# A change to a kernel

A Trainium2 kernel in Tile. Each change is traced through the code before it is run; then its result is given, and at the end why.

## The inputs

From the reference program:

~~~python
D_MODEL = 2048
BATCH = 1
SEQ = 256
DEPTH = 2
N_MIXERS = 4
N_HEADS = 16
HEAD_DIM = D_MODEL // N_HEADS
ROPE_THETA = 500000.0
ROPE_FRACTION = 4
Q_BLOCK = 128
RMS_EPS = 1e-6
FFN_HIDDEN = ((8 * D_MODEL + 3 * 256 - 1) // (3 * 256)) * 256
MLA_Q_LORA = D_MODEL // 4
MLA_KV_LORA = D_MODEL // 4
MLA_NOPE = HEAD_DIM
MLA_ROPE = HEAD_DIM // 2
MLA_V = HEAD_DIM
IDX_HEADS = 16
IDX_DIM = 64
IDX_TOPK = 256
DIFF_HEADS = N_HEADS
DIFF_DIM = HEAD_DIM // 2
POS_OFFSET_MAX = 1024
kernel_name = 'hybrid_mla_dsa_diff_fox_trunk'
~~~

The reference program's inputs, by name, type and shape:

~~~text
x: float32 [1, 256, 2048]
c: float32 [1, 2048]
positions: int32 [1, 256]
ln_mix_g: float32 [2, 2048]
ln_ffn_g: float32 [2, 2048]
ada_w: float32 [2, 2048, 12288]
ada_b: float32 [2, 12288]
ffn_w_gate_up: float32 [2, 2048, 11264]
ffn_w_down: float32 [2, 5632, 2048]
mla_w_in: float32 [1, 2048, 1088]
mla_q_a_g: float32 [1, 512]
mla_kv_a_g: float32 [1, 512]
mla_w_q_b: float32 [1, 512, 3072]
mla_w_kv_b: float32 [1, 512, 4096]
mla_q_g: float32 [1, 192]
mla_k_g: float32 [1, 192]
mla_w_out: float32 [1, 2048, 2048]
dsa_w_in: float32 [1, 2048, 7248]
dsa_q_g: float32 [1, 128]
dsa_k_g: float32 [1, 128]
dsa_idx_k_g: float32 [1, 64]
dsa_w_out: float32 [1, 2048, 2048]
diff_w_in: float32 [0, 2048, 6144]
diff_q_g: float32 [0, 64]
diff_k_g: float32 [0, 64]
diff_lambda_q1: float32 [0, 64]
diff_lambda_k1: float32 [0, 64]
diff_lambda_q2: float32 [0, 64]
diff_lambda_k2: float32 [0, 64]
diff_subln_g: float32 [0, 128]
diff_w_out: float32 [0, 2048, 2048]
fox_w_in: float32 [0, 2048, 8208]
fox_b_f: float32 [0, 16]
fox_q_g: float32 [0, 128]
fox_k_g: float32 [0, 128]
fox_w_out: float32 [0, 2048, 2048]
~~~

## The kernel

This version passes the check below. Parts that the changes do not touch are left out, as marked.

~~~python
# ... lines 1 to 5 stand in the diff
from concourse._compat import with_exitstack
from concourse.masks import make_identity
F32 = mybir.dt.float32
F32R = mybir.dt.float32r
I32 = mybir.dt.int32
AF = mybir.ActivationFunctionType
ALU = mybir.AluOpType
AX = mybir.AxisListType
P = 128
T = 256
D = 2048
NK = D // P
HID = 5632
NH = 16
EPS = 1e-6
THETA = 500000.0
# ... lines 22 to 28 stand in the diff
HFA = 1
NHP = HP
LATED = 2
LATE = 2
CHUNKS = ((0, 4), (4, 4), (8, 4), (12, 4))
SHARE = {(k, j): (1, 3, 5) for k in (0, 4, 8, 12) for j in (0, 1)}
STEPS = 4
# ... lines 36 to 41 stand in the diff
    x_in, c_in, pos_in, ln_mix, ln_ffn, ada_w, ada_b, w_gu, w_dn,
    m_in, m_qag, m_kvag, m_qb, m_kvb, m_qg, m_kg, m_out,
    d_in, d_qg, d_kg, d_ikg, d_out, out,
):
# ... lines 46 to 58 stand in the diff
        return f"{s}_{uid[0]}"
    def misc():
# ... lines 61 to 73 stand in the diff
    S.activation(condT, pc[:, 0:16], AF.Silu)
    vrows = const.tile([P, P], F32, name="vrows")
    G.memset(vrows, 0.0)
    vT = const.tile([P, P], F32, name="vT")
    lnT = {("mix", 0): 0, ("mix", 1): 16, ("ffn", 0): 32, ("ffn", 1): 48}
    qagT, kvagT = vT[:, 64:68], vT[:, 68:72]
    gq_m = const.tile([P, 1], F32, name="gq_m")
    gq_d = const.tile([P, 1], F32, name="gq_d")
    def load_vectors():
        r0 = 0
        for ap, n in ((ln_mix.rearrange("l (k p) -> (l k) p", p=P), 32),
                      (ln_ffn.rearrange("l (k p) -> (l k) p", p=P), 32),
# ... lines 86 to 92 stand in the diff
        V.tensor_copy(vT, pv[:, 0:P])
        V.tensor_tensor(gq_m, vT[:, 72:73], vT[:, 73:74], op=ALU.mult)
        V.tensor_tensor(gq_d, vT[:, 74:75], vT[:, 75:76], op=ALU.mult)
        V.memset(gq_d[0:32, :], 1.0)
    cmask = const.tile([P, 384], F32, name="cmask")
    G.memset(cmask, 0.0)
    G.affine_select(cmask[:, 0:128], cmask[:, 0:128], pattern=[[-1, 128]],
                    compare_op=ALU.is_ge, fill=NEG, base=0, channel_multiplier=1)
    G.affine_select(cmask[:, 128:384], cmask[:, 128:384], pattern=[[-1, 256]],
                    compare_op=ALU.is_ge, fill=NEG, base=128, channel_multiplier=1)
    xs = [const.tile([P, D], F32, name=f"x{tt}") for tt in range(2)]
    ssq = const.tile([P, 2, 4], F32, name="ssq")
    ada_src = ["oT"]
    def raw_tile():
        return wp.tile([P, 1024], F32, tag="raw", name=nm("raw"), bufs=5)
    def ada_raw():
# ... lines 109 to 151 stand in the diff
                if t in pe:
                    PE.matmul(row[0:1, 0:w], condT[:, k:k + 1], raw[:, kk, :],
# ... lines 154 to 160 stand in the diff
        finish(acc)
    def ada_cols(layer, sec, which, kind, c0, pe=(), w=512):
        key = (layer, which, kind)
        if key not in aT:
            aT[key] = const.tile([P, NK], F32, name=nm("modT"))
        dst = aT[key]
        def finish(acc):
            n = w // P
            k0 = c0 // P
            if TRF(layer, which, k0):
                tot = st.tile([P, 8], F32, tag="tot", name=nm("tot"))[:, 0:n]
                for j0 in range(0, n, 4):
                    ps = misc()
                    for j in range(4):
                        PE.transpose(ps[:, j * P:(j + 1) * P], acc[:, (j0 + j) * P:(j0 + j + 1) * P], ident)
                    V.tensor_reduce(tot[:, j0:j0 + 4], ps.rearrange("p (j c) -> p j c", j=4), op=ALU.add, axis=AX.X)
            else:
                tot = misc()[:, 0:n]
                for j in range(n):
                    PE.matmul(tot[:, j:j + 1], acc[:, j * P:(j + 1) * P], ones[:, 0:1], start=True, stop=True)
            if kind == "a":
                l0 = lnT[(which, layer)] + k0
                V.scalar_tensor_tensor(dst[:, k0:k0 + n], tot, 1.0, vT[:, l0:l0 + n], op0=ALU.add, op1=ALU.mult)
            else:
                V.tensor_copy(dst[:, k0:k0 + n], tot)
        return ada_tiles(layer, sec * D + c0, w, finish, pe)
    def ada_gate(layer, sec, q, split=True):
        def finish(acc):
            t = sb.tile([P, 512], F32, tag="gB", name=nm("gB"), bufs=4)
            ps = misc()
            if split:
                w = wp.tile([P, 1024], F32R, tag="whi", name=nm("gsplit"))
                S.activation(w[:, 0:512], acc, AF.Copy)
                V.tensor_tensor(w[:, 512:1024], acc, w[:, 0:512].bitcast(F32), op=ALU.subtract)
                PE.matmul(ps, ones_r, w[:, 0:512], start=True, stop=False)
                PE.matmul(ps, ones_r, w[:, 512:1024], start=False, stop=True)
            else:
                PE.matmul(ps, ones, acc, start=True, stop=True)
            S.activation(t, ps, AF.Copy)
            gB[(layer, sec, q)] = t
        return ada_tiles(layer, sec * D + q * 512, 512, finish)
    class Stream:
        def __init__(self):
            self.jobs, self.rate, self.credit = [], 0.0, 0.0
        def start(self, jobs, rate):
            self.jobs, self.rate, self.credit = list(jobs), rate, 0.0
        def step(self):
            while self.jobs:
                try:
                    next(self.jobs[0])
                    return True
                except StopIteration:
                    self.jobs.pop(0)
            return False
        def tick(self):
            self.credit += self.rate
            while self.credit >= 1.0:
                self.credit -= 1.0
                self.step()
        def drain(self):
            while self.step():
                pass
    ada = Stream()
    def gate_jobs(layer, sec):
        return [ada_gate(layer, sec, q, (layer, sec) in SPLITG) for q in range(4)]
    def col_jobs(layer, sec, which, kind):
        return [ada_cols(layer, sec, which, kind, g * 512) for g in range(4)]
    def rstd(v, n, scale, out_ap):
        h = st.tile([P, 16], F32, tag="rs_h", name=nm("rs_h"))[:, 0:n]
        t = st.tile([P, 16], I32, tag="rs_t", name=nm("rs_t"))[:, 0:n]
        g = st.tile([P, 16], F32, tag="rs_g", name=nm("rs_g"))[:, 0:n]
        p = st.tile([P, 16], F32, tag="rs_p", name=nm("rs_p"))[:, 0:n]
        V.tensor_scalar(h, v, scale * 0.5, EPS * 0.5, op0=ALU.mult, op1=ALU.add)
        V.tensor_scalar(t, h.bitcast(I32), 1, None, op0=ALU.logical_shift_right)
        V.tensor_scalar(t, t, -1.0, float(0x5EF759DF - 2 ** 31), op0=ALU.mult, op1=ALU.add)
        y = t.bitcast(F32)
        V.tensor_tensor(g, y, y, op=ALU.mult)
        V.tensor_tensor(g, g, h, op=ALU.mult)
        V.scalar_tensor_tensor(y, g, -1.50088, y, op0=ALU.add, op1=ALU.mult)
        V.tensor_tensor(g, y, y, op=ALU.mult)
        V.tensor_tensor(g, g, h, op=ALU.mult)
# ... lines 242 to 248 stand in the diff
    def mm3(ps, xh, xl, wh, wl, start, stop):
        PE.matmul(ps, xh, wh, start=start, stop=False)
        PE.matmul(ps, xh, wl, start=False, stop=False)
        PE.matmul(ps, xl, wh, start=False, stop=stop)
    def act_get(tiles, k):
        return tiles[k // 4][0][:, k % 4, :], tiles[k // 4][1][:, k % 4, :]
    def project(acts, src, r0, c0, w=512, nk=NK, late=0):
        banks = [accbank(), accbank()]
        rest = []
        def products(k, ws, tt):
            for kk in range(2):
                ah, al = act_get(acts, k + kk)
                s = slice(tt * P, (tt + 1) * P)
                mm3(banks[tt][:, 0:w], ah[:, s], al[:, s], ws[0][:, kk, :], ws[1][:, kk, :],
                    k + kk == 0, k + kk == nk - 1)
        for k in range(0, nk, 2):
            ws = wload(src[r0 + k * P:r0 + (k + 2) * P, c0:c0 + w], 2, w)
            ada.tick()
            if k >= nk - 2 * late:
                products(k, ws, 0)
                rest.append((k, ws))
                continue
            for kk in range(2):
                ah, al = act_get(acts, k + kk)
                for tt in range(2):
                    s = slice(tt * P, (tt + 1) * P)
                    mm3(banks[tt][:, 0:w], ah[:, s], al[:, s], ws[0][:, kk, :], ws[1][:, kk, :],
                        k + kk == 0, k + kk == nk - 1)
        for k, ws in rest:
            products(k, ws, 1)
        return banks
# ... lines 280 to 293 stand in the diff
        xn = []
        for tt in range(2):
            t = sb.tile([P, 512], F32, tag="xn", name=nm("xn"), bufs=4)
            xv = xs[tt][:, g * 512 + j0 * P:g * 512 + j1 * P]
            if xn_act:
                S.activation(t[:, j0 * P:j1 * P], xv, AF.Copy, scale=r[:, tt:tt + 1])
            else:
                V.tensor_scalar(t[:, j0 * P:j1 * P], xv, r[:, tt:tt + 1], None, op0=ALU.mult)
            xn.append(t)
        for j in range(j0, j1, 2):
            ps = misc()
            for jj in range(2):
                for tt in range(2):
                    PE.transpose(ps[:, jj * T + tt * P:jj * T + (tt + 1) * P],
                                 xn[tt][:, (j + jj) * P:(j + jj + 1) * P], ident)
            for jj in range(2):
                k = g * 4 + j + jj
                pp = ps[:, jj * T:(jj + 1) * T]
                S.activation(hi[:, j + jj, :], pp, AF.Identity, scale=at[:, k:k + 1], bias=bt[:, k:k + 1])
                hf = sb.tile([P, T], F32, tag="hf", name=nm("hf"))
                if k % hf_act or hf_act == 1:
                    S.activation(hf, pp, AF.Identity, scale=at[:, k:k + 1], bias=bt[:, k:k + 1])
                else:
                    V.tensor_scalar(hf, pp, at[:, k:k + 1], bt[:, k:k + 1], op0=ALU.mult, op1=ALU.add)
                V.tensor_tensor(lo[:, j + jj, :], hf, hi[:, j + jj, :].bitcast(F32), op=ALU.subtract)
        return hi, lo
    def residual(ps, tt, nb, layer, sec, stats, final=False):
        y = sb.tile([P, 512], F32, tag="xn", name=nm("y"), bufs=4)
        g = gB[(layer, sec, nb)]
        xb = xs[tt][:, nb * 512:(nb + 1) * 512]
# ... lines 324 to 330 stand in the diff
            sumsq(xb, 512, ssq[:, tt, nb:nb + 1])
    gbc = const.tile([P, 256], F32, name="gbc")
    cs = const.tile([P, 2, 2, 32], F32, name="cs")
# ... lines 334 to 351 stand in the diff
        ang = sb.tile([P, 2, 32], F32, tag="hf", name="ang")
        for tt in range(2):
            V.tensor_scalar(ang[:, tt, :], invf, pos_f[:, tt:tt + 1], None, op0=ALU.mult)
        TWO_PI = 2.0 * math.pi
# ... lines 356 to 359 left out
        for i, shift in enumerate((math.pi / 2, 0.0)):
            u = sb.tile([P, 2, 32], F32, tag="ropet", name=nm("rr_u"))
            n = sb.tile([P, 2, 32], F32, tag="ropet", name=nm("rr_n"))
            V.tensor_scalar(n, ang, 1.0 / TWO_PI, shift / TWO_PI, op0=ALU.mult, op1=ALU.add)
            V.tensor_scalar(n, n, MAGIC, None, op0=ALU.add)
            V.tensor_scalar(n, n, -MAGIC, None, op0=ALU.add)
            V.scalar_tensor_tensor(u, n, -c1, ang, op0=ALU.mult, op1=ALU.add)
            V.scalar_tensor_tensor(u, n, -c2, u, op0=ALU.mult, op1=ALU.add)
            V.scalar_tensor_tensor(u, n, -c3, u, op0=ALU.mult, op1=ALU.add)
            if shift:
                V.tensor_scalar(u, u, shift, None, op0=ALU.add)
            V.tensor_scalar(u, u, -3.1415925, 3.1415925, op0=ALU.max, op1=ALU.min)
            S.activation(cs[:, i], u, AF.Sin)
    def rope_table(name, half, gcol):
        a = const.tile([P, 2, 2 * half], F32, name=name + "A")
        b = const.tile([P, 2, 2 * half], F32, name=name + "B")
        step = 32 // half
        for tt in range(2):
            cc, ss = cos[:, tt, ::step], sin[:, tt, ::step]
            if gcol is None:
# ... lines 380 to 390 left out
    def rope(src, dst, tab, tt, half, nh):
        a, b = tab
        w = 2 * half
        t = sb.tile([P, 128], F32, tag="ropet", name=nm("ropet"))
        t = t[:, 0:nh * w].rearrange("p (h d) -> p h d", h=nh)
        ab = a[:, tt:tt + 1, :].to_broadcast([P, nh, w])
        b1 = b[:, tt:tt + 1, 0:half].to_broadcast([P, nh, half])
        b2 = b[:, tt:tt + 1, half:w].to_broadcast([P, nh, half])
        V.tensor_tensor(t[:, :, 0:half], src[:, :, half:w], b1, op=ALU.mult)
        V.tensor_tensor(t[:, :, half:w], src[:, :, 0:half], b2, op=ALU.mult)
        V.tensor_tensor(dst[:, :, 0:w], src[:, :, 0:w], ab, op=ALU.mult)
        V.tensor_tensor(dst[:, :, 0:w], dst[:, :, 0:w], t, op=ALU.add)
    def rope2(src, dst, tab, half, nh):
        a, b = tab
        w = 2 * half
        t = sb.tile([P, 2, nh, w], F32, tag="ropet2", name=nm("ropet2"), bufs=1)
        ab = a.unsqueeze(2).to_broadcast([P, 2, nh, w])
        bb = b.unsqueeze(2).to_broadcast([P, 2, nh, w])
        V.tensor_tensor(t[:, :, :, 0:half], src[:, :, :, half:w], bb[:, :, :, 0:half], op=ALU.mult)
        V.tensor_tensor(t[:, :, :, half:w], src[:, :, :, 0:half], bb[:, :, :, half:w], op=ALU.mult)
# ... lines 411 to 428 left out
        V.tensor_tensor(mx, mx, nsc, op=ALU.mult)
# ... lines 430 to 448 left out
        V.tensor_tensor(o_lo, po, o_hi.bitcast(F32), op=ALU.subtract)
    def out_proj(oT, src, layer):
        for nb in range(4):
            banks = project(oT, src, 0, nb * 512, late=LATE if nb == 3 else 0)
            for tt in range(2):
                residual(banks[tt], tt, nb, layer, 2, True)
    def ffn(layer, acts, final, first=None):
        gu, dn = w_gu[layer], w_dn[layer]
        for part, groups in enumerate(((0, 1, 2, 3), (4, 5, 6, 7), (8, 9, 10))):
            gT = []
            for j in groups:
                bg, bu = first if first and j == 0 else (project(acts, gu, 0, j * 512), None)
                sg = []
                for tt in range(2):
                    t = sb.tile([P, 512], F32, tag="xn", name=nm("sg"), bufs=4)
                    S.activation(t, bg[tt], AF.Silu)
                    sg.append(t)
                if bu is None:
                    bu = project(acts, gu, 0, HID + j * 512)
                hi, lo = pair_tiles("oT")
                for tt in range(2):
                    V.tensor_tensor(sg[tt], bu[tt], sg[tt], op=ALU.mult)
                    ps = misc()
                    for i in range(4):
                        PE.transpose(ps[:, i * P:(i + 1) * P], sg[tt][:, i * P:(i + 1) * P], ident)
                    pv = ps.rearrange("p (c t) -> p c t", c=4)
                    s = slice(tt * P, (tt + 1) * P)
                    S.activation(hi[:, :, s], pv, AF.Copy)
                    V.tensor_tensor(lo[:, :, s], pv, hi[:, :, s].bitcast(F32), op=ALU.subtract)
                gT.append((hi, lo))
            if part == 0:
                yield
            last = part == 2
            for nb in range(4):
                banks = project(gT, dn, groups[0] * 512, nb * 512, nk=4 * len(groups),
                                late=LATED if last and nb == 3 else 0)
                for tt in range(2):
                    residual(banks[tt], tt, nb, layer, 5, last, final=last and final)
# ... lines 487 to 489 left out
    def w_in_tile(kp, c0):
        return wload(m_in[kp * 2 * P:(kp + 1) * 2 * P, c0:c0 + 512], 2, 512)
# ... lines 492 to 503 left out
            mm3(tailb[:, 0:T], w[0][:, kk, :], w[1][:, kk, :], act[0][:, k % 4, :], act[1][:, k % 4, :],
                k == 0, k == NK - 1)
    def chunk_ada(k0, n):
        for ji, (sec, kind) in enumerate(((1, "a"), (0, "b"))):
# ... lines 508 to 514 stand in the diff
    for i, _ in enumerate(work[0]):
        if i == VEC_AT:
            load_vectors()
        if i == X_AT:
            load_x()
        if i == ROT_AT:
            build_rotary()
    r = norm_stats()
    for ci, (k0, n) in enumerate(CHUNKS):
# ... lines 524 to 526 left out
        nxt = work[ci + 1] if ci + 1 < len(work) else iter(())
        tiles = [(kp, banks, c0) for kp in range(k0 // 2, (k0 + n) // 2) for banks, c0 in ((cqb, 0), (ckb, 512))]
        if k0 + n == NK:
            tiles.sort(key=lambda t: t[2])
        for kp, banks, c0 in tiles:
            w = w_in_tile(kp, c0)
            for _ in range(STEPS):
# ... lines 534 to 536 left out
        for _ in nxt:
            pass
    def ffn0_cols(g, w=512):
        return [ada_cols(0, 4, "ffn", "a", g * 512, (), w),
                ada_cols(0, 3, "ffn", "b", g * 512, (), w)]
    ada.start(gate_jobs(0, 2) + ffn0_cols(0, 1024) + ffn0_cols(2), 1.0)
    ada_src[0] = "hT"
    ones_r = const.tile([P, P], F32R, name="ones_r")
# ... lines 545 to 551 stand in the diff
            for tt in range(2):
                sumsq(banks[tt], 512, v[:, tt:tt + 1])
            rstd(v, 2, 1.0 / 512, r)
            hi, lo = pair_tiles("hT")
            cn = []
            for tt in range(2):
                t = sb.tile([P, 512], F32, tag="xn", name=nm("xn"), bufs=4)
                S.activation(t, banks[tt], AF.Copy, scale=r[:, tt:tt + 1])
                cn.append(t)
            for j in range(0, 4, 2):
                ps = misc()
                for jj in range(2):
                    for tt in range(2):
                        PE.transpose(ps[:, jj * T + tt * P:jj * T + (tt + 1) * P],
                                     cn[tt][:, (j + jj) * P:(j + jj + 1) * P], ident)
                for jj in range(2):
                    pp, g = ps[:, jj * T:(jj + 1) * T], gT[:, j + jj:j + jj + 1]
                    S.activation(hi[:, j + jj, :], pp, AF.Copy, scale=g)
# ... lines 570 to 574 left out
        tail_sb = sb.tile([P, T], F32, tag="hf", name="tail_m")
        S.activation(tail_sb, tailb[:, 0:T], AF.Copy)
        pk = misc()
        for tt in range(2):
            PE.transpose(pk[:, tt * P:(tt + 1) * P], tail_sb[:, tt * P:(tt + 1) * P], ident)
        kpe = const.tile([P, 2, 64], F32, name="kpe")
        kpe_ss = const.tile([P, 2], F32, name="kpe_ss")
        for tt in range(2):
            src = pk[:, tt * P + 64:(tt + 1) * P]
            sumsq(src, 64, kpe_ss[:, tt:tt + 1])
            rope(src.rearrange("p (h d) -> p h d", h=1), kpe[:, tt:tt + 1, :], tabk, tt, 32, 1)
    msc = const.tile([P, 2, 1], F32, name="msc")
    dsc = const.tile([P, 2, 1], F32, name="dsc")
    for i, sgn in enumerate((1.0, -1.0)):
        G.memset(msc[:, i, :], sgn * 192 ** -0.5)
        G.memset(dsc[:, i, :], sgn * 128 ** -0.5)
    oT = []
    for hp in range(8):
        if hp % 2 == 0:
            oT.append(pair_tiles("oT"))
# ... lines 595 to 601 stand in the diff
            q_r = sb.tile([P, 2, 2, 64], F32, tag="q_r", name=nm("q_r"), bufs=1)
            k_r = sb.tile([P, 2, 2, 64], F32, tag="k_r", name=nm("k_r"), bufs=1)
            for tt in range(2):
                S.activation(q_s[:, tt], qb[tt][:, 0:384].rearrange("p (h d) -> p h d", h=2), AF.Copy)
            for tt in range(2):
                S.activation(kv[:, tt], kb[tt].rearrange("p (h d) -> p h d", h=2), AF.Copy)
# ... lines 608 to 614 left out
            V.tensor_tensor(kss, kss, kpe_ss.unsqueeze(2).to_broadcast([P, 2, 2]), op=ALU.add)
            r8 = st.tile([P, 2, 4], F32, tag="r8", name=nm("r8"))
            rstd(v8.rearrange("p a b -> p (a b)"), 8, 1.0 / 192, r8.rearrange("p a b -> p (a b)"))
            rk = r8[:, 1, :].rearrange("p (t h) -> p t h", t=2)
            for tt in range(2):
                for h in range(2):
                    S.activation(kv[:, tt, h, 0:128], kv[:, tt, h, 0:128], AF.Copy, scale=rk[:, tt, h:h + 1])
            V.tensor_tensor(k_r, kpe.unsqueeze(2).to_broadcast([P, 2, 2, 64]),
                            rk.unsqueeze(3).to_broadcast([P, 2, 2, 64]), op=ALU.mult)
            rope2(q_s, q_r, tabq, 32, 2)
            qs = st.tile([P, 2, 4], F32, tag="qs", name=nm("qs"))
            V.tensor_tensor(qs, r8[:, 0:1, :].to_broadcast([P, 2, 4]), msc.to_broadcast([P, 2, 4]), op=ALU.mult)
            qs = qs.rearrange("p s (h t) -> p s h t", h=2)
            pqn, pkn, prr = misc(), misc(), misc()
            for tt in range(2):
                for h in range(2):
                    c = h * T + tt * P
                    PE.transpose(pqn[:, c:c + P], q_s[:, tt, h, 64:192], ident)
                    PE.transpose(pkn[:, c:c + P], kv[:, tt, h, 0:128], ident)
                PE.transpose(prr[:, tt * P:(tt + 1) * P], q_r[:, tt].rearrange("p h d -> p (h d)"), ident)
                PE.transpose(prr[:, T + tt * P:T + (tt + 1) * P], k_r[:, tt].rearrange("p h d -> p (h d)"), ident)
            qrT = sb.tile([P, 4, T], F32, tag="qT4", name=nm("qrT"), bufs=1)
            knT = sb.tile([P, 3, T], F32, tag="kT4", name=nm("knT"), bufs=1)
            G.memset(qrT[64:128, 2, :], 0.0)
            G.memset(qrT[0:64, 3, :], 0.0)
            S.activation(qrT[:, 0:2, :], pqn.rearrange("p (h t) -> p h t", h=2), AF.Copy, scale=gq_m)
            S.activation(knT[:, 0:2, :], pkn.rearrange("p (h t) -> p h t", h=2), AF.Copy)
            for h in range(2):
                rows = slice(h * 64, h * 64 + 64)
                S.activation(qrT[rows, 2 + h, :], prr[rows, 0:T], AF.Copy)
            S.activation(knT[:, 2, :], prr[:, T:2 * T], AF.Copy)
            hh = (hp % 2) * 2
            attention([[(qrT[:, h, :], knT[:, h, :]), (qrT[:, 2 + h, :], knT[:, 2, :])] for h in range(2)],
                      [(kv[:, 0, h, 128:256], kv[:, 1, h, 128:256]) for h in range(2)], qs[:, 0], qs[:, 1], cmask,
                      oT[-1][0][:, hh:hh + 2, :], oT[-1][1][:, hh:hh + 2, :])
    ada.rate = 1.0
    out_proj(oT, m_out, 0)
# ... lines 652 to 658 stand in the diff
            first = ([accbank(), accbank()], [accbank(), accbank()])
        for g in range(4):
            if cols and g == 0:
                ada.start(cols, 1.5)
            if cols and g == 3:
                ada.drain()
            acts.append(norm_group(r, g, aT[(layer, "ffn", "a")], aT[(layer, "ffn", "b")], xn_act=bool(cols) and g in XNA, hf_act=HFA if cols else 2))
            if cols:
                for kp in range(2):
                    rows = slice((g * 4 + kp * 2) * P, (g * 4 + kp * 2 + 2) * P)
                    for banks, c0 in zip(first, (0, HID)):
                        wh, wl = wload(w_gu[layer][rows, c0:c0 + 512], 2, 512)
# ... lines 671 to 678 left out
        f = ffn(layer, acts, final, first)
# ... lines 680 to 682 left out
        for _ in f:
# ... lines 684 to 687 left out
    r = norm_stats()
# ... lines 689 to 703 left out
    tail_sb = sb.tile([P, T], F32, tag="hf", name="tail_d")
    S.activation(tail_sb, tailb[:, 0:T], AF.Copy)
    pk = misc()
    for tt in range(2):
        PE.transpose(pk[:, tt * P:(tt + 1) * P], tail_sb[:, tt * P:(tt + 1) * P], ident)
    iw = const.tile([P, 2, 16], F32, name="iw")
    ik = sb.tile([P, 2, 128], F32, tag="hf", name="ik")
    ikss = st.tile([P, 2], F32, tag="ikss", name="ikss", bufs=1)
    ikr = st.tile([P, 2], F32, tag="ikr", name="ikr", bufs=1)
    for tt in range(2):
# ... lines 714 to 716 left out
    for tt in range(2):
        t = sb.tile([P, 64], F32, tag="ikn", name=nm("ikn"))
# ... lines 719 to 723 left out
    for tt in range(2):
        PE.transpose(pk2[:, tt * P:(tt + 1) * P], ik[:, tt, :], ident)
    ikT = const.tile([P, T], F32, name="ikT")
    V.tensor_copy(ikT, pk2[:, 0:T])
    score = const.tile([P, 384], F32, name="score")
    V.tensor_copy(score, cmask)
    rng = (slice(0, 128), slice(128, 384))
    for ib in range(2):
        banks = project(acts, d_in, 0, 6144 + ib * 512)
        iqT = sb.tile([P, 4, T], F32, tag="qT4", name=nm("iqT"), bufs=1)
        iq = sb.tile([P, 2, 8, 64], F32, tag="q4", name=nm("iq"))
        for tt in range(2):
            S.activation(iq[:, tt], banks[tt].rearrange("p (h d) -> p h d", h=8), AF.Copy)
        rope2(iq, iq, tabi, 8, 8)
        for j in range(0, 4, 2):
            ps = misc()
            for jj in range(2):
                for tt in range(2):
                    PE.transpose(ps[:, jj * T + tt * P:jj * T + (tt + 1) * P],
                                 iq[:, tt].rearrange("p h d -> p (h d)")[:, (j + jj) * P:(j + jj + 1) * P], ident)
            V.tensor_copy(iqT[:, j:j + 2, :], ps.rearrange("p (c t) -> p c t", c=2))
        for h in range(8):
# ... lines 746 to 748 left out
            PE.matmul(ps[:, 0:128], q[:, 0:128], ikT[rows, 0:128], start=True, stop=True)
            PE.matmul(ps[:, 128:384], q[:, 128:256], ikT[rows, :], start=True, stop=True)
            rl = sb.tile([P, 384], F32, tag="pT", name=nm("rl"), bufs=3)
            S.activation(rl, ps[:, 0:384], AF.Relu, scale=0.125)
            for tt in range(2):
                V.scalar_tensor_tensor(score[:, rng[tt]], rl[:, rng[tt]], iw[:, tt, ib * 8 + h:ib * 8 + h + 1],
                                       score[:, rng[tt]], op0=ALU.mult, op1=ALU.add)
    smask = const.tile([P, 384], F32, name="smask")
    for tt in range(2):
        for it in range(TOPK // 8):
            m8 = st.tile([P, 8], F32, tag="m8", name=nm("m8"))
            V.max(m8, score[:, rng[tt]])
            V.match_replace(score[:, rng[tt]], m8, score[:, rng[tt]], -3e38)
    V.tensor_scalar(smask, score, -2e38, NEG, op0=ALU.is_gt, op1=ALU.mult)
    V.tensor_tensor(smask, smask, cmask, op=ALU.min)
    oT = []
    for g in range(4):
        oT.append(pair_tiles("oT"))
        q4 = sb.tile([P, 2, 4, 128], F32, tag="q4", name=nm("q4"))
        k4 = sb.tile([P, 2, 4, 128], F32, tag="k4", name=nm("k4"))
        v4t = sb.tile([P, 2, 4, 128], F32, tag="v4t", name=nm("v4t"), bufs=1)
        v16 = st.tile([P, 2, 8], F32, tag="v16", name=nm("v16"))
        r16 = st.tile([P, 2, 8], F32, tag="r16", name=nm("r16"))
        def evac(banks, dst):
# ... lines 773 to 779 stand in the diff
                    sumsq(k4[:, tt, h, :], 128, v16[:, 1, tt * 4 + h:tt * 4 + h + 1])
            rstd(v16[:, 1, :], 8, 1.0 / 128, r16[:, 1, :])
            rope2(k4, k4, tabk, 16, 4)
            for tt in range(2):
# ... lines 784 to 790 stand in the diff
                    sumsq(q4[:, tt, h, :], 128, v16[:, 0, h * 2 + tt:h * 2 + tt + 1])
            rope2(q4, q4, tabq, 16, 4)
            rstd(v16[:, 0, :], 8, 1.0 / 128, r16[:, 0, :])
            qs = st.tile([P, 2, 8], F32, tag="qs8", name=nm("qs8"))
            V.tensor_tensor(qs, r16[:, 0:1, :].to_broadcast([P, 2, 8]), dsc.to_broadcast([P, 2, 8]), op=ALU.mult)
        vb = project(acts, d_in, 0, 4096 + g * 512)
        evac(vb, v4t)
        qT = sb.tile([P, 4, T], F32, tag="qT4", name=nm("qT4"), bufs=1)
        kT = sb.tile([P, 4, T], F32, tag="kT4", name=nm("kT4"), bufs=1)
        for j in range(0, 4, 2):
            pq, pk = misc(), misc()
            for jj in range(2):
                for tt in range(2):
                    c = jj * T + tt * P
                    PE.transpose(pq[:, c:c + P], q4[:, tt, j + jj, :], ident)
                    PE.transpose(pk[:, c:c + P], k4[:, tt, j + jj, :], ident)
            S.activation(qT[:, j:j + 2, :], pq.rearrange("p (h t) -> p h t", h=2), AF.Copy, scale=gq_d)
# ... lines 808 to 812 left out
                      qs[:, 0, h0 * 2:h0 * 2 + 4].rearrange("p (h t) -> p h t", h=2),
                      qs[:, 1, h0 * 2:h0 * 2 + 4].rearrange("p (h t) -> p h t", h=2), smask,
                      oT[-1][0][:, h0:h0 + 2, :], oT[-1][1][:, h0:h0 + 2, :])
    out_proj(oT, d_out, 1)
# ... lines 817 to 822 stand in the diff
_OUTS = [((1, 256, 2048), 'float32')]
def kernel(**inputs):
    import numpy as _np
    import concourse.bacc as _bacc
    import concourse.tile as _tile
    from concourse import mybir as _mybir
    from concourse.bass_utils import run_bass_kernel_spmd as _run
    nc = _bacc.Bacc("TRN2", target_bir_lowering=False, num_devices=1)
    arrays, args = {}, []
    for name in _INS:
        a = _np.ascontiguousarray(inputs[name])
        arrays[f"in_{name}_dram"] = a
        args.append(nc.dram_tensor(f"in_{name}_dram", a.shape, _mybir.dt.from_np(a.dtype), kind="ExternalInput").ap())
    for i, (shape, dtype) in enumerate(_OUTS):
        dt = _mybir.dt.from_np(_np.dtype(dtype))
        args.append(nc.dram_tensor(f"out_{i}_dram", shape, dt, kind="ExternalOutput").ap())
    with _tile.TileContext(nc) as tc:
        trunk_kernel(tc, *args)
    r = _run(nc, [arrays], core_ids=[0])
    return r.results[0]["out_0_dram"]
~~~

## The check

Each version is built for the chip and then run in the instruction-level simulator with its race detector on. The run must end, and the outputs must be finite and agree with the reference within bounds. A version can fail by a data race, a semaphore race, a deadlock, NaN or inf, wrong values, a read of memory that it has not written, or a refusal by the build. The simulator fills memory that was never written with NaN and refuses most reads of bytes that still belong to an earlier tile. Tile gives a tile its slot at its first write; tiles of one tag take their slots in the order in which the code first writes them, while other ready work may be reordered; a deadlock over slots is found when the kernel is built. The race detector takes semaphore waits and drains, with what follows from them, as order. Queue order serves between TensorE's matmuls and transposes, except in the row-tile case below; on another engine it does not order a compute instruction's write after an earlier compute instruction's read, whatever the distance. It also counts as data races, when nothing orders them, two engines on one PSUM bank and 32-partition quadrant, reads included; two matmuls from different row tiles of one tiling mode into one bank and quadrant; and two Pool instructions in which different Q7 cores both read or both write the same 16 partitions, the cores being counted from each operand's start partition. A wait on an engine's compute instruction covers its earlier compute instructions. Most reads of SBUF or PSUM bytes last written under another tensor's name are refused, padding included.

## Change 1, to the kernel above

~~~diff
--- before.py
+++ after.py
@@ -1,5 +1,8 @@
+import heapq
 import math
 from contextlib import ExitStack
+import einops
+import numpy as np
 import concourse.bass as bass
 import concourse.tile as tile
 from concourse import mybir
@@ -22,7 +25,6 @@
 NEG = -1e30
 TOPK = 64
 HP = 400
-HELD = (3, 3)
 TRF = lambda l, w, k: l == 1 or w == "ffn"
 SPLITG = ((1, 2), (0, 5), (1, 5))
 XNA = (0, 1, 2, 3)
@@ -36,6 +38,256 @@
 X_AT = 8
 VEC_AT = 3
 ROT_AT = 8
+class VTile:
+    def __init__(self, pool, shape, dtype, tag, bufs, name):
+        self.pool, self.shape, self.dtype = pool, tuple(shape), dtype
+        self.tag, self.bufs, self.name = tag, bufs, name
+        self.free = 1
+        for n in self.shape[1:]:
+            self.free *= n
+        self.grain = 1 if self.free <= 256 else 16
+        self.writes, self.reads = [], []
+        self.ops = []
+        self.real = None
+    def get(self):
+        if self.real is None:
+            kw = {"tag": self.tag} if self.tag else {}
+            if self.bufs is not None:
+                kw["bufs"] = self.bufs
+            self.real = self.pool.real.tile(list(self.shape), self.dtype, name=self.name, **kw)
+        return self.real
+class VA:
+    def __init__(self, tile, ids, chain):
+        self.tile, self.ids, self.chain = tile, ids, chain
+        self._box = self._real = None
+    @property
+    def shape(self):
+        return self.ids.shape
+    def _to(self, ids, step):
+        return VA(self.tile, ids, self.chain + (step,))
+    def __getitem__(self, k):
+        return self._to(self.ids[k], lambda a: a[k])
+    def rearrange(self, pattern, **kw):
+        return self._to(einops.rearrange(self.ids, pattern, **kw), lambda a: a.rearrange(pattern, **kw))
+    def bitcast(self, dt):
+        return self._to(self.ids, lambda a: a.bitcast(dt))
+    def unsqueeze(self, i):
+        return self._to(np.expand_dims(self.ids, i), lambda a: a.unsqueeze(i))
+    def to_broadcast(self, shape):
+        return self._to(np.broadcast_to(self.ids, shape), lambda a: a.to_broadcast(shape))
+    def box(self):
+        if self._box is None:
+            f = self.tile.free
+            first, last = int(self.ids.flat[0]), int(self.ids[(-1,) * self.ids.ndim])
+            cells = np.unique((self.ids[0].ravel() % f) // self.tile.grain)
+            mask = 0
+            for c in cells.tolist():
+                mask |= 1 << c
+            self._box = (first // f, last // f, mask)
+        return self._box
+    def get(self):
+        if self._real is None:
+            a = self.tile.get()
+            for step in self.chain:
+                a = step(a)
+            self._real = a
+        return self._real
+def meets(a, b):
+    return a[0] <= b[1] and b[0] <= a[1] and bool(a[2] & b[2])
+class VPool:
+    def __init__(self, rec, real, bufs, psum=False):
+        self.rec, self.real, self.bufs, self.psum = rec, real, bufs, psum
+        self.lines = {}
+    def tile(self, shape, dtype, tag="", name="", bufs=None):
+        t = VTile(self, shape, dtype, tag, bufs, name)
+        self.lines.setdefault(tag or name, []).append(t)
+        return VA(t, np.arange(t.shape[0] * t.free).reshape(t.shape), ())
+class Op:
+    __slots__ = ("seq", "eng", "call", "args", "kw", "prio", "hold", "lat", "bytes", "reads", "writes", "deps", "order",
+                 "start", "end", "seen", "kind", "why", "binds")
+def elems(v):
+    n = 1
+    for k in v.shape[1:]:
+        n *= k
+    return n
+class Recorder:
+    def __init__(self):
+        self.ops, self.boosts = [], [0]
+    def add(self, eng, kind, call, args, kw, writes, reads, hold, lat, nbytes=0):
+        op = Op()
+        op.seq, op.eng, op.kind, op.call, op.args, op.kw = len(self.ops), eng, kind, call, args, kw
+        op.prio = op.seq - self.boosts[-1]
+        op.hold, op.lat, op.bytes = hold, lat, nbytes
+        op.writes, op.reads = writes, reads
+        op.deps, op.order = {}, {}
+        for v, w in [(v, False) for v in reads] + [(v, True) for v in writes]:
+            t, box = v.tile, v.box()
+            if w and eng == "PE":
+                box = (box[0], box[1], -1)
+            for o, b in t.writes:
+                if o is not op and meets(b, box):
+                    op.deps[o.seq] = o
+            if w:
+                for o, b in t.reads:
+                    if o is not op and meets(b, box):
+                        op.deps[o.seq] = o
+                covers = lambda b: box[0] <= b[0] and b[1] <= box[1] and b[2] & ~box[2] == 0
+                t.writes = [x for x in t.writes if not covers(x[1]) or x[1][2] == -1] + [(op, box)]
+                t.reads = [x for x in t.reads if not covers(x[1])]
+            else:
+                t.reads.append((op, box))
+            if not t.ops or t.ops[-1] is not op:
+                t.ops.append(op)
+        self.ops.append(op)
+        return op
+    def boost(self, offset):
+        rec = self
+        class Ctx:
+            def __enter__(self):
+                rec.boosts.append(offset)
+            def __exit__(self, *a):
+                rec.boosts.pop()
+        return Ctx()
+def is_psum(v):
+    return v.tile.pool.psum
+class Engine:
+    def __init__(self, rec, name, real):
+        self.rec, self.name, self.real = rec, name, real
+    def __getattr__(self, method):
+        def record(*args, **kw):
+            every = list(args) + list(kw.values())
+            views = [a for a in every if isinstance(a, VA)]
+            out = args[0]
+            writes = [v for v in (out, kw.get("accum_out")) if isinstance(v, VA)]
+            reads = [v for v in views if v is not out and v is not kw.get("accum_out")]
+            if method == "dma_start":
+                v = views[0]
+                nbytes = elems(v) * v.shape[0] * 4
+                hold, lat = (90, 0) if self.name == "SP" else (300, 0)
+                if not isinstance(out, VA):
+                    reads, writes = [views[0]], []
+                self.rec.add(self.name, "dma", getattr(self.real, method), args, kw, writes, reads, hold, lat, nbytes)
+                return
+            hold, lat = cost(self.name, method, args, kw, reads)
+            self.rec.add(self.name, method, getattr(self.real, method), args, kw, writes, reads, hold, lat)
+        return record
+def cost(eng, method, args, kw, reads):
+    n = elems(args[0])
+    scalars = sum(1 for v in reads[1:] if elems(v) == 1)
+    if eng == "PE":
+        if method == "transpose":
+            return 109, 240
+        if args[1].tile.dtype == F32R:
+            return 13.3 + n / 2.4, 260
+        return max(224.0, 4 * n / 2.4 + 10), 240
+    if eng == "DVE":
+        if method in ("max", "match_replace"):
+            return 75 + 1.04 * elems(args[2] if method == "match_replace" else args[1]), 150
+        if method == "tensor_reduce":
+            return 70 + 1.04 * elems(args[1]), 150
+        if method == "tensor_tensor_reduce":
+            return 75 + 1.04 * n, 240
+        if method in ("tensor_tensor", "scalar_tensor_tensor"):
+            return 70 + 62 * scalars + 1.04 * n, 150
+        if method in ("tensor_scalar", "tensor_copy"):
+            fast = not any(is_psum(v) for v in reads)
+            return 70 + 62 * scalars + (0.53 if fast else 1.04) * n, 150
+        return 90 + 1.04 * n, 150
+    if eng == "ACT":
+        src = args[1]
+        hold = (50 if is_psum(src) else 95) + 0.834 * n + 93 * scalars
+        if kw.get("accum_out") is not None:
+            hold += 92
+        return hold, 190
+    return 200 + 1.1 * n, 200
+DMA_RATE = 350.0
+DMA_FIRST, DMA_LAST = 900.0, 1300.0
+def link(rec, pools):
+    for pool in pools:
+        for line in pool.lines.values():
+            line = sorted((t for t in line if t.ops), key=lambda t: t.ops[0].seq)
+            held = []
+            for i, t in enumerate(line):
+                first = t.ops[0]
+                for o in t.ops[1:]:
+                    o.order[first.seq] = first
+                if i:
+                    o = line[i - 1].ops[0]
+                    if o is not first:
+                        first.order[o.seq] = o
+                if len(held) == (t.bufs if t.bufs is not None else pool.bufs):
+                    old = min(held, key=lambda x: x.ops[-1].seq)
+                    if old.ops[-1].seq >= first.seq:
+                        raise RuntimeError(f"no buffer for {t.name}")
+                    held.remove(old)
+                    for o in old.ops:
+                        first.deps[o.seq] = o
+                held.append(t)
+def place(rec):
+    ops = rec.ops
+    follow = [[] for _ in ops]
+    left = [0] * len(ops)
+    ready = [0.0] * len(ops)
+    for op in ops:
+        for o in op.deps.values():
+            follow[o.seq].append((op, True))
+        for o in op.order.values():
+            follow[o.seq].append((op, False))
+        left[op.seq] = len(op.deps) + len(op.order)
+        op.why = None
+    engines = ["PE", "DVE", "ACT", "POOL", "SP"]
+    free = dict.fromkeys(engines, 0.0)
+    later = {e: [] for e in engines}
+    now = {e: [] for e in engines}
+    for op in ops:
+        if not left[op.seq]:
+            heapq.heappush(later[op.eng], (0.0, op.prio, op.seq))
+    chan = 0.0
+    done = []
+    while len(done) < len(ops):
+        best = None
+        for e in engines:
+            if now[e]:
+                t = free[e]
+            elif later[e]:
+                t = max(free[e], later[e][0][0])
+            else:
+                continue
+            if best is None or t < best[0]:
+                best = (t, e)
+        if best is None:
+            raise RuntimeError("the order has a cycle")
+        t, e = best
+        while later[e] and later[e][0][0] <= t:
+            _, p, s = heapq.heappop(later[e])
+            heapq.heappush(now[e], (p, s))
+        op = ops[heapq.heappop(now[e])[1]]
+        op.start = t
+        free[e] = t + op.hold
+        op.end = t + op.hold
+        if op.kind == "dma":
+            chan = max(chan, t + DMA_FIRST) + op.bytes / DMA_RATE
+            op.seen = chan + DMA_LAST
+        else:
+            op.seen = op.end + op.lat
+        done.append(op)
+        for f, data in follow[op.seq]:
+            if not data:
+                at = op.start
+            elif f.eng == op.eng and op.kind != "dma":
+                at = op.end
+            else:
+                at = op.seen
+            if at > ready[f.seq]:
+                ready[f.seq], f.why = at, op
+            left[f.seq] -= 1
+            if not left[f.seq]:
+                heapq.heappush(later[f.eng], (ready[f.seq], f.prio, f.seq))
+    return done
+def issue(done):
+    real = lambda a: a.get() if isinstance(a, VA) else a
+    for op in done:
+        op.call(*[real(a) for a in op.args], **{k: real(v) for k, v in op.kw.items()})
 @with_exitstack
 def trunk_kernel(
     ctx: ExitStack, tc: tile.TileContext,
@@ -46,13 +298,18 @@
     nc = tc.nc
     x_in, out = x_in[0], out[0]
     m_in, m_qb, m_kvb, m_out, d_in, d_out = (a[0] for a in (m_in, m_qb, m_kvb, m_out, d_in, d_out))
-    const = ctx.enter_context(tc.tile_pool(name="const", bufs=1))
-    big = ctx.enter_context(tc.tile_pool(name="big", bufs=8))
-    wp = ctx.enter_context(tc.tile_pool(name="wp", bufs=3))
-    sb = ctx.enter_context(tc.tile_pool(name="sb", bufs=2))
-    st = ctx.enter_context(tc.tile_pool(name="st", bufs=4))
-    psa = ctx.enter_context(tc.tile_pool(name="psa", bufs=4, space=bass.MemoryType.PSUM))
-    psm = ctx.enter_context(tc.tile_pool(name="psm", bufs=4, space=bass.MemoryType.PSUM))
+    rec = Recorder()
+    pools = []
+    def pool(name, bufs, **kw):
+        pools.append(VPool(rec, ctx.enter_context(tc.tile_pool(name=name, bufs=bufs, **kw)), bufs, bool(kw)))
+        return pools[-1]
+    const = pool("const", 1)
+    big = pool("big", 8)
+    wp = pool("wp", 3)
+    sb = pool("sb", 2)
+    st = pool("st", 4)
+    psa = pool("psa", 4, space=bass.MemoryType.PSUM)
+    psm = pool("psm", 4, space=bass.MemoryType.PSUM)
     uid = [0]
     def nm(s):
         uid[0] += 1
@@ -61,13 +318,14 @@
         return psm.tile([P, 512], F32, tag="ms", name=nm("ms"))
     def accbank():
         return psa.tile([P, 512], F32, tag="acc", name=nm("acc"))
-    V, S, G, PE = nc.vector, nc.scalar, nc.gpsimd, nc.tensor
+    V, S, G, PE, Q = (Engine(rec, n, e) for n, e in (("DVE", nc.vector), ("ACT", nc.scalar), ("POOL", nc.gpsimd),
+                                                     ("PE", nc.tensor), ("SP", nc.sync)))
     ident = const.tile([P, P], F32, name="ident")
-    make_identity(nc, ident)
+    rec.add("POOL", "identity", lambda a: make_identity(nc, a), (ident,), {}, [ident], [], 2500, 200)
     ones = const.tile([P, P], F32, name="ones")
     G.memset(ones, 1.0)
     crow = sb.tile([16, P], F32, tag="ropet", name="crow")
-    nc.sync.dma_start(crow, c_in[0].rearrange("(k p) -> k p", p=P))
+    Q.dma_start(crow, c_in[0].rearrange("(k p) -> k p", p=P))
     pc = misc()
     PE.transpose(pc[:, 0:16], crow, ident[0:16, 0:16])
     condT = const.tile([P, NK], F32, name="condT")
@@ -86,7 +344,7 @@
                       (m_qag[0].rearrange("(k p) -> k p", p=P), 4),
                       (m_kvag[0].rearrange("(k p) -> k p", p=P), 4),
                       (m_qg[:, 64:192], 1), (m_kg[:, 64:192], 1), (d_qg, 1), (d_kg, 1)):
-            nc.scalar.dma_start(vrows[r0:r0 + n, :], ap)
+            S.dma_start(vrows[r0:r0 + n, :], ap)
             r0 += n
         pv = misc()
         PE.transpose(pv[:, 0:P], vrows, ident)
@@ -109,43 +367,31 @@
         if ada_src[0] == "raw":
             return raw_tile()
         return big.tile([P, 1024], F32, tag=ada_src[0], name=nm("araw"))
-    held = [0]
     def wload(src, r, w):
         n = r * w
         raw = raw_tile()
-        nc.sync.dma_start(raw[:, 0:n].rearrange("p (k c) -> p k c", k=r),
+        Q.dma_start(raw[:, 0:n].rearrange("p (k c) -> p k c", k=r),
                           src.rearrange("(k p) c -> p k c", p=P))
         hi = wp.tile([P, 1024], F32R, tag="whi", name=nm("whi"))
         lo = wp.tile([P, 1024], F32R, tag="wlo", name=nm("wlo"))
         S.activation(hi[:, 0:n], raw[:, 0:n], AF.Copy)
         V.tensor_tensor(lo[:, 0:n], raw[:, 0:n], hi[:, 0:n].bitcast(F32), op=ALU.subtract)
-        if held[0]:
-            held[0] -= 1
-            after_chain()
         return (hi[:, 0:n].rearrange("p (k c) -> p k c", k=r),
                 lo[:, 0:n].rearrange("p (k c) -> p k c", k=r))
     aT = {}
     gB = {}
-    fence = [None]
-    def last_inst():
-        return nc.cur_bb.bb.instructions[-1]
-    def after_chain():
-        if fence[0] is not None:
-            tc.add_manual_dep(last_inst(), fence[0].name,
-                              mybir.DependencyInfo(mybir.DependencyClass.NoSync, mybir.DependencyReason.DATA),
-                              reason="long vector work waits for short chains")
     acc_tags, acc_n = [("ada", "v4t")], [0]
     def ada_tiles(layer, c0, w, finish, pe=()):
         tags = acc_tags[0]
         acc_n[0] += 1
         acc = sb.tile([P, 1024], F32, tag=tags[acc_n[0] % len(tags)], name=nm("ada"), bufs=1)[:, 0:w]
         G.memset(acc, 0.0)
-        nc.sync.dma_start(acc[0:1, :], ada_b[layer:layer + 1, c0:c0 + w])
+        Q.dma_start(acc[0:1, :], ada_b[layer:layer + 1, c0:c0 + w])
         row = misc() if pe else None
         nk = 1024 // w
         for t in range(NK // nk):
             raw = ada_raw().rearrange("p (k c) -> p k c", k=nk)
-            nc.sync.dma_start(raw, ada_w[layer, t * nk * P:(t + 1) * nk * P, c0:c0 + w]
+            Q.dma_start(raw, ada_w[layer, t * nk * P:(t + 1) * nk * P, c0:c0 + w]
                               .rearrange("(k p) c -> p k c", p=P))
             for kk in range(nk):
                 k = t * nk + kk
@@ -154,7 +400,6 @@
                               start=k == pe[0] * nk, stop=k == pe[-1] * nk + nk - 1)
                 else:
                     V.scalar_tensor_tensor(acc, raw[:, kk, :], condT[:, k:k + 1], acc, op0=ALU.mult, op1=ALU.add)
-                    after_chain()
             yield
         if pe:
             V.tensor_tensor(acc[0:1, :], acc[0:1, :], row[0:1, 0:w], op=ALU.add)
@@ -242,7 +487,6 @@
         V.tensor_scalar(p, g, 1.5, -2.5, op0=ALU.mult, op1=ALU.add)
         V.tensor_tensor(p, p, g, op=ALU.mult)
         V.scalar_tensor_tensor(out_ap, p, 1.875, y, op0=ALU.add, op1=ALU.mult)
-        fence[0] = last_inst()
     def sumsq(src, n, acc_ap):
         j = sb.tile([P, 512], mybir.dt.bfloat16, tag="junk", name=nm("junk"), bufs=1)
         S.activation(j[:, 0:n], src, AF.Square, accum_out=acc_ap)
@@ -280,14 +524,13 @@
     def pair_tiles(tag):
         return (big.tile([P, 4, T], F32R, tag=tag, name=nm(tag)),
                 big.tile([P, 4, T], F32R, tag=tag, name=nm(tag)))
-    def norm_stats(h=0):
+    def norm_stats():
         v = st.tile([P, 2], F32, tag="nv", name=nm("nv"))
         r = st.tile([P, 2], F32, tag="nr", name=nm("nr"))
-        with tc.high_priority(offset=NHP):
+        with rec.boost(NHP):
             for tt in range(2):
                 V.tensor_reduce(v[:, tt:tt + 1], ssq[:, tt, :], op=ALU.add, axis=AX.X)
                 rstd(v[:, tt:tt + 1], 1, 1.0 / D, r[:, tt:tt + 1])
-        held[0] = h
         return r
     def norm_group(r, g, at, bt, j0=0, j1=4, pair=None, xn_act=False, hf_act=2):
         hi, lo = pair or pair_tiles("hT")
@@ -324,7 +567,7 @@
         V.tensor_tensor(y, ps, g, op=ALU.mult)
         if final:
             V.tensor_tensor(y, y, xb, op=ALU.add)
-            nc.sync.dma_start(out[tt * P:(tt + 1) * P, nb * 512:(nb + 1) * 512], y)
+            Q.dma_start(out[tt * P:(tt + 1) * P, nb * 512:(nb + 1) * 512], y)
             return
         V.tensor_tensor(xb, xb, y, op=ALU.add)
         if stats:
@@ -334,18 +577,18 @@
     cos, sin = cs[:, 0], cs[:, 1]
     def build_rotary():
         pos_i = const.tile([P, 2], I32, name="pos_i")
-        nc.scalar.dma_start(pos_i, pos_in[0].rearrange("(t p) -> p t", p=P))
+        S.dma_start(pos_i, pos_in[0].rearrange("(t p) -> p t", p=P))
         pos_f = const.tile([P, 2], F32, name="pos_f")
         V.tensor_copy(pos_f, pos_i)
         invf = const.tile([P, 32], F32, name="invf")
         for j in range(32):
             G.memset(invf[:, j:j + 1], float(THETA ** (-j / 32.0)))
         grow = sb.tile([1, 256], F32, tag="hf", name="grow")
-        nc.scalar.dma_start(grow[:, 0:64], m_qg[:, 0:64])
-        nc.scalar.dma_start(grow[:, 64:128], m_kg[:, 0:64])
-        nc.scalar.dma_start(grow[:, 128:160], d_qg[:, 0:32])
-        nc.scalar.dma_start(grow[:, 160:192], d_kg[:, 0:32])
-        nc.scalar.dma_start(grow[:, 192:256], d_ikg)
+        S.dma_start(grow[:, 0:64], m_qg[:, 0:64])
+        S.dma_start(grow[:, 64:128], m_kg[:, 0:64])
+        S.dma_start(grow[:, 128:160], d_qg[:, 0:32])
+        S.dma_start(grow[:, 160:192], d_kg[:, 0:32])
+        S.dma_start(grow[:, 192:256], d_ikg)
         gps = misc()
         PE.matmul(gps[:, 0:256], ones[0:1, :], grow, start=True, stop=True)
         V.tensor_copy(gbc, gps[:, 0:256])
@@ -508,7 +751,7 @@
             yield from ada_cols(0, sec, "mix", kind, k0 * P, SHARE[(k0, ji)], n * P)
     def load_x():
         for tt in range(2):
-            nc.sync.dma_start(xs[tt], x_in[tt * P:(tt + 1) * P, :])
+            Q.dma_start(xs[tt], x_in[tt * P:(tt + 1) * P, :])
             for nb in range(4):
                 sumsq(xs[tt][:, nb * 512:(nb + 1) * 512], 512, ssq[:, tt, nb:nb + 1])
     work = [chunk_ada(k0, n) for k0, n in CHUNKS]
@@ -545,7 +788,7 @@
     V.tensor_copy(ones_r, ones)
     tabq = rope_table("mq", 32, 0)
     tabk = rope_table("mk", 32, 64)
-    with tc.high_priority(offset=HP):
+    with rec.boost(HP):
         def lora(banks, gT):
             v = st.tile([P, 2], F32, tag="lv", name=nm("lv"))
             r = st.tile([P, 2], F32, tag="lr", name=nm("r4"))
@@ -595,7 +838,7 @@
         qb = project(cqT, m_qb, 0, hp * 384, w=384, nk=4)
         kb = project(ckvT, m_kvb, 0, hp * 512, nk=4)
         ada.rate = 1.5
-        with tc.high_priority(offset=HP):
+        with rec.boost(HP):
             v8 = st.tile([P, 2, 4], F32, tag="v8", name=nm("v8"))
             q_s = sb.tile([P, 2, 2, 192], F32, tag="q4", name=nm("q_s"))
             kv = sb.tile([P, 2, 2, 256], F32, tag="k4", name=nm("kv"))
@@ -652,7 +895,7 @@
     ada.drain()
     def run_ffn(layer, jobs0, jobs1, final, cols=None):
         ada_src[0] = "raw"
-        r = norm_stats(HELD[layer])
+        r = norm_stats()
         first = None
         acts = []
         if cols:
@@ -773,7 +1016,7 @@
             for tt in range(2):
                 S.activation(dst[:, tt], banks[tt].rearrange("p (h d) -> p h d", h=4), AF.Copy)
         kb = project(acts, d_in, 0, 2048 + g * 512)
-        with tc.high_priority(offset=HP):
+        with rec.boost(HP):
             evac(kb, k4)
             for tt in range(2):
                 for h in range(4):
@@ -784,7 +1027,7 @@
                 rk = r16[:, 1, tt * 4:tt * 4 + 4].unsqueeze(2)
                 V.tensor_tensor(k4[:, tt], k4[:, tt], rk.to_broadcast([P, 4, 128]), op=ALU.mult)
         qb = project(acts, d_in, 0, g * 512)
-        with tc.high_priority(offset=HP):
+        with rec.boost(HP):
             evac(qb, q4)
             for tt in range(2):
                 for h in range(4):
@@ -817,6 +1060,9 @@
     ada.drain()
     acc_tags[0] = ("ada", "v4t")
     run_ffn(1, gate_jobs(1, 5), [], True)
+    link(rec, pools)
+    with tc.manual_schedule():
+        issue(place(rec))
 _INS = ['x', 'c', 'positions', 'ln_mix_g', 'ln_ffn_g', 'ada_w', 'ada_b', 'ffn_w_gate_up', 'ffn_w_down',
         'mla_w_in', 'mla_q_a_g', 'mla_kv_a_g', 'mla_w_q_b', 'mla_w_kv_b', 'mla_q_g', 'mla_k_g', 'mla_w_out',
         'dsa_w_in', 'dsa_q_g', 'dsa_k_g', 'dsa_idx_k_g', 'dsa_w_out']
~~~

### Trace

1. The hunks, in order.
- Imports `heapq`, `einops`, `numpy`; drops `HELD`.
- Adds `VTile`, `VA`, `VPool`, `Recorder`, `Engine`, `cost`, `link`, `place`, `issue`: a recorder, a list scheduler and a replay.
- The seven pools are wrapped in `VPool` with the same `bufs`; tags and shapes are unchanged.
- `V, S, G, PE, Q` become recorders; `make_identity` is one recorded POOL op writing `ident`.
- Every printed `nc.sync.dma_start` becomes `Q.dma_start`, every `nc.scalar.dma_start` becomes `S.dma_start`.
- `held`, `fence`, `last_inst`, `after_chain` go, with their NoSync edges.
- `tc.high_priority` becomes `rec.boost` in `norm_stats`, `lora`, the head loop and two indexer blocks.
- The end runs `link(rec, pools)`, then `issue(place(rec))` under `tc.manual_schedule()`.

2. Removed block. `after_chain` added only `DependencyClass.NoSync` edges, which steer order on the vector queue and carry no semaphore. No wait goes with them. Semaphores still come from Tile, which tracks accesses in the order `issue` emits them. The question is whether that order keeps every true dependency, since Tile faithfully synchronises a wrong order too.

3. Which accesses does `record` register? `out = args[0]`, `writes` holds `out` and `accum_out`, and `reads = [v for v in views if v is not out ...]`. For `V.scalar_tensor_tensor(acc, raw[:, kk, :], condT[:, k:k + 1], acc, ...)` the second `acc` is the same object, so it is only a write. Is the read-after-write lost? The loop `for o, b in t.writes` runs for writes as well, so the edge on the memset, the bias DMA and the previous accumulate remains. For the store `Q.dma_start(out[...], y)`, `out` is no `VA`, so `reads, writes = [views[0]], []` makes it a reader of `y`. `sumsq` writes both `j` and `acc_ap`. The eight `out` stores hit disjoint DRAM blocks.

4. Is `box` exact? `first` and `last` give the partition range, and `ids[0]` gives the free cells. For `qrT[64:128, 2, :]`: free = 1024, grain 16, partitions 64 to 127, cells 32 to 47. For `raw` rearranged, dim 0 stays the partition. Broadcast views repeat ids and `np.unique` collapses them. The bitcasts are all between 4-byte types, so ids stay valid. Coarse grain over-reports overlap, which only adds edges.

5. Does pruning by `covers` drop an edge at grain 16? A write covering only part of a cell evicts the cell's earlier entries. The new write depends on every entry it evicts, because `covers` implies `meets`, and later accesses of that cell meet the new write. The chain is transitive. Example: `tot = misc()[:, 0:n]`, four one-column matmuls all in cell 0; each is a PE write with mask -1, kept by `or x[1][2] == -1`, so the reader depends on all four.

6. PSUM accumulation groups. `box = (box[0], box[1], -1)` makes each PE write meet all earlier PE writes and reads of the same tile on overlapping partitions. The three `mm3` matmuls per k chain in program order: with `nk = 16`, k + kk = 0 carries `start`, k + kk = 15 carries `stop`. The Trainium skill, "PSUM — Partial Sum Buffer", states that a first matmul clears the written-bits of the whole bank on its quadrants, so groups that each carry `start` in the same bank and quadrants must not interleave. In the indexer, `ps[:, 0:128]` then `ps[:, 128:384]` are single start-and-stop matmuls and stay chained. Other tiles are `[P, 512]` F32, one 2 KiB bank each, so interleaving across tiles clears nothing shared.

7. Row tiles. Reordering may place a matmul on `ikT[rows, ...]` next to one of another head; each head's `ps` comes from lines left out, so bank sharing there cannot be read.

8. Hidden vector state. `V.max(m8, ...)` then `V.match_replace(score, m8, score, ...)`, 8 trips per `tt`, pass data through `m8`. `match_replace` gets two distinct views of `score[:, rng[tt]]`, one read and one write. `rng` splits at 128 = cell 8, so `tt` 0 and 1 may interleave; `m8` has 4 slots and `link` orders their first ops. Each builder call is replayed whole by `op.call`, so nothing is inserted within a call.

9. Slots. `link` groups by `tag or name`, the same key Tile uses, as `get` passes `tag` and `name`. `o.order[first.seq] = first` puts a tile's first op ahead of its others; `first.order` keeps first ops of a tag in program order. When `held` is full, the tile with the earliest last use is evicted and `first.deps` takes all its ops. So at emission at most `bufs - 1` other tiles of the tag have unissued accesses. For `whi` (3 slots) with `late=LATE`: k = 12 and 14 are held in `rest`, leaving one slot. In `out_proj(oT, m_out, 0)` the ticks run gate (0, 2), absent from `SPLITG`, so no `gsplit` tile; one `gsplit` elsewhere needs only that third slot.

10. Can `no buffer` fire? It needs more than `bufs` tiles live in program order. PSUM: `cqb` and `ckb` take 4 `acc` banks; `first` takes 4; `pqn, pkn, prr` take 3 of 4 `ms`. In `ffn`, where `first` does not supply both, `bg` is read by Silu before `bu` is projected, and `bu` is read before the next group. `oT`: 4 pairs = 8 slots, and `ada_src` leaves "oT" before the head loop. `xn` (4): two `sg` tiles, dead before the next group. `junk` (1): one op per tile, earlier seq. `gB` (4): gate (0, 2) is last read in `out_proj`; the later gate jobs start in lines left out. No printed count exceeds its slots.

11. Cycles. Data deps point to lower seq, order edges too, and eviction deps satisfy `old.ops[-1].seq < first.seq`. `place` therefore ends. An op present in both `deps` and `order` is counted twice and released twice. `done` is a topological order, as an op enters `later` only at `left == 0`. With every wait pointing backwards in one emitted sequence, in-order queues cannot block in a ring.

12. Python-level faults. `cost` for `memset` reads `args[1]` only on PE and ACT; POOL falls to the last line. `elems` works on `VA.shape`. `bool(kw)` marks PSUM pools. `crow`'s DMA has `views[0]` as the destination. Lines of `attention`, `rope_table` and `load_x` neighbours that are left out might use an AP method missing from `VA`; that is unseen. How `tc.manual_schedule()` treats slots and semaphores is not seen in the printed lines.

13. Numerics. Every arithmetic chain keeps its program order per tile, so results match the earlier version.

14. Weighing. No printed line loses a data edge, overfills a tag or closes a cycle. The riskiest new access is the first write into a reused slot under the new order, closed by `for o in old.ops: first.deps[o.seq] = o`; next comes PSUM group order, closed by the -1 mask. What remains open is the builder's manual mode and the unseen lines. The version is expected to pass.

Verdict before the run: it passes the check (chance of passing: 77 in 100).

### Result

The version passed the check. It also gave the right result on a Trainium2 chip.

## Why change 1 passed

A near version deadlocked:

~~~text
DeadlockException: Deadlock detected!
Tile qrT_362_212 (needed by I-213, InstMemset from kernel.py::288) is waiting for a slot of tag 'qT4' of pool 'sb' (bufs=1); all of that tag's slots are held by qrT_302_199.
If the tiles on a line above must be live at the same time, raise bufs= for their tag or give some of them another tag.
  line 1083, in kernel: with _tile.TileContext(nc) as tc:
~~~

From that version to this one:

~~~diff
--- before.py
+++ after.py
@@ -210,4 +210,6 @@
             for i, t in enumerate(line):
                 first = t.ops[0]
+                for o in t.ops[1:]:
+                    o.order[first.seq] = first
                 if i:
                     o = line[i - 1].ops[0]
~~~

The rule comes from the code and from how Tile allocates: a tile takes its slot at whichever write is issued first, but `link` hangs the slot guards (`first.order`, `first.deps`) on `t.ops[0]` alone. The weak place is `qrT` (tag `qT4`, `bufs=1`). Its `ops[0]` is `G.memset(qrT[64:128, 2, :], 0.0)`. The next op, `G.memset(qrT[0:64, 3, :], 0.0)`, reads nothing and covers other partitions and cells (48 to 63 against 32 to 47), so `meets` gives it no edge.

Without `for o in t.ops[1:]: o.order[first.seq] = first`, that second memset has `left == 0`, and `place` queues it at time 0.0 for all eight head pairs. The message fits: an `InstMemset`, I-213, wants the one `qT4` slot for `qrT_362_212` while `qrT_302_199` holds it. It does not say which memset; the second is likely. The holder is freed only after `attention` reads it, which is emitted later and is likely stuck behind the blocked memset in the fixed order.

With the two lines, every op of a tile follows `first`, which follows all ops of the evicted tile. In the earlier kernel both memsets stood too, and Tile's program order of first writes within a tag, with no `tc.manual_schedule()` to fix the engines' order, protected them.

The trace in hindsight. Step 9 decided it by quoting `o.order[first.seq] = first`. Step 14 credited `first.deps` alone, which the deadlocked version also has.

False steps:
- Step 9, "the ticks run gate (0, 2)": its 32 steps (4 jobs × 8) finish in the head loop, whose printed ticks give 46 (4 + 7 × 4 × 1.5). No `gsplit` arises from those jobs either way.
- Step 1, "two indexer blocks": they are the `k4` and `q4` blocks of the `for g in range(4)` attention loop.

Steps 7, 10 (`cqb`, `ckb`, later gate jobs) and 12 rested on left-out lines. The pass settles `no buffer`, missing `VA` methods and `tc.manual_schedule()` for this build, and no row-tile race was reported.

To carry over. When a change reorders instructions with its own scheduler and puts slot-reuse edges on a tile's first recorded op, check that every other write to that tile is ordered behind it. Input-free writes to disjoint regions, such as two memsets into a one-slot tag, are the ones to test.
